# Respacing the wave-to-wave state recurrence across the inversion levels of the RWKV pair loop, on the tensor, vector and scalar engines

A Trainium2 kernel in raw Bass, reviewed for correctness before it was run.

## The reference

~~~python
import math
import jax
import jax.numpy as jnp
from jax import lax
import numpy as np
D_MODEL = 1024
BATCH = 1
SEQ = 1024
DEPTH = 2
DEC_BATCH = 1
DEC_SEQ = 64
PAST_LEN = 256
CHUNK = 64
HEAD_DIM = 64
D_MIX = D_MODEL
RMS_EPS = 1e-6
NEG_INF = -1e30
N_EVEN = (DEPTH + 1) // 2
N_ODD = DEPTH // 2
H_A = (D_MIX // 2) // HEAD_DIM
KVH_A = 2
G_A = H_A // KVH_A
WINDOW = 128
A_LEFT = WINDOW // CHUNK
A_KEEP = min(WINDOW, PAST_LEN)
T5_BUCKETS = 32
T5_MAX_DIST = 128
C_B = D_MIX // 2
H_B = C_B // HEAD_DIM
DECAY_LORA = 64
ICLR_LORA = 64
VRES_LORA = 32
GATE_LORA = 128
LNX_EPS = 64e-5
B_SPLITS = (C_B, DECAY_LORA, C_B, C_B, ICLR_LORA, GATE_LORA)
B_PROJ = sum(B_SPLITS)
H_C = (D_MIX // 2) // HEAD_DIM
C_LEFT = 8
C_KEEP = min(C_LEFT * CHUNK, PAST_LEN)
REL_CLIP = 128
C_D = D_MIX // 2
CONV_W = 31
LN_EPS = 1e-5
D_FF = -(-8 * D_MODEL // (3 * 256)) * 256
E_SPLITS = (H_A * HEAD_DIM, KVH_A * HEAD_DIM, KVH_A * HEAD_DIM, B_PROJ)
O_SPLITS = (H_C * HEAD_DIM, H_C * HEAD_DIM, H_C * HEAD_DIM, 2 * C_D)
E_IN = sum(E_SPLITS)
O_IN = sum(O_SPLITS)
kernel_name = 'hybrid_streaming_encoder_step'
def split_cols(p, sizes):
    return jnp.split(p, np.cumsum(sizes)[:-1].tolist(), axis=-1)
def rmsnorm(x, g):
    xf = x.astype(jnp.float32)
    y = xf * lax.rsqrt(jnp.mean(xf * xf, axis=-1, keepdims=True) + RMS_EPS)
    return (y * g.astype(jnp.float32)).astype(x.dtype)
def t5_bucket(rel):
    nb = T5_BUCKETS // 2
    exact = nb // 2
    n = np.abs(rel)
    nf = np.maximum(n, exact).astype(np.float32)
    large = exact + (np.log(nf / exact) / math.log(T5_MAX_DIST / exact) * (nb - exact)).astype(np.int32)
    return np.where(rel > 0, nb, 0) + np.where(n < exact, n, np.minimum(large, nb - 1))
def t5_bias(table, rel):
    b = table[jnp.asarray(t5_bucket(rel))]
    return jnp.moveaxis(b, -1, 0).reshape((KVH_A, G_A) + rel.shape).astype(jnp.float32)
def clipped_rel_bias(table, dist):
    idx = np.clip(dist, -REL_CLIP, REL_CLIP) + REL_CLIP
    return table[:, jnp.asarray(idx)][:, None].astype(jnp.float32)
def chunk_band(t, n_left):
    b, s = t.shape[:2]
    nc = s // CHUNK
    tp = jnp.pad(t, ((0, 0), (n_left * CHUNK, 0)) + ((0, 0),) * (t.ndim - 2))
    tc = tp.reshape((b, nc + n_left, CHUNK) + t.shape[2:])
    return jnp.concatenate([tc[:, o:o + nc] for o in range(n_left + 1)], axis=2)
def prompt_band_geometry(n_left, seq):
    nk = (n_left + 1) * CHUNK
    rel = np.arange(nk)[None, :] - n_left * CHUNK - np.arange(CHUNK)[:, None]
    kpos = (np.arange(seq // CHUNK)[:, None] - n_left) * CHUNK + np.arange(nk)[None, :]
    return rel, jnp.asarray(kpos >= 0)[:, None, None, None, :]
def sample_rel(keep, t):
    qpos = PAST_LEN + np.arange(t)
    kpos = np.concatenate([PAST_LEN - keep + np.arange(keep), PAST_LEN + np.arange(t)])
    return kpos[None, :] - qpos[:, None]
def attend(q, k, v, bias, mask, sink):
    s = jnp.einsum('...qhgd,...khd->...hgqk', q, k).astype(jnp.float32) * (HEAD_DIM ** -0.5) + bias
    if mask is not None:
        s = jnp.where(mask, s, NEG_INF)
    if sink is None:
        p = jax.nn.softmax(s, axis=-1)
    else:
        sk = sink.astype(jnp.float32)[..., None, None]
        m = jnp.maximum(jnp.max(s, axis=-1, keepdims=True), sk)
        e = jnp.exp(s - m)
        p = e / (jnp.sum(e, axis=-1, keepdims=True) + jnp.exp(sk - m))
    return jnp.einsum('...hgqk,...khd->...qhgd', p.astype(v.dtype), v)
def mixer_a(q, k, v, sink, t5_table, cache):
    b, t = q.shape[:2]
    q = q.reshape(b, t, KVH_A, G_A, HEAD_DIM)
    sk = sink.reshape(KVH_A, G_A)
    if cache is None:
        rel, valid = prompt_band_geometry(A_LEFT, t)
        qc = q.reshape(b, t // CHUNK, CHUNK, KVH_A, G_A, HEAD_DIM)
        o = attend(qc, chunk_band(k, A_LEFT), chunk_band(v, A_LEFT), t5_bias(t5_table, rel), valid, sk)
        new = (k[:, -WINDOW:], v[:, -WINDOW:])
    else:
        ck, cv = cache
        rel = sample_rel(ck.shape[1], t)
        kk = jnp.concatenate([ck.astype(k.dtype), k], axis=1)
        vv = jnp.concatenate([cv.astype(v.dtype), v], axis=1)
        o = attend(q, kk, vv, t5_bias(t5_table, rel), None, sk)
        new = (k, v)
    return o.reshape(b, t, H_A * HEAD_DIM), new
def mixer_c(q, k, v, rel_table, cache):
    b, t = q.shape[:2]
    q = q[:, :, :, None, :]
    if cache is None:
        rel, valid = prompt_band_geometry(C_LEFT, t)
        qc = q.reshape(b, t // CHUNK, CHUNK, H_C, 1, HEAD_DIM)
        o = attend(qc, chunk_band(k, C_LEFT), chunk_band(v, C_LEFT), clipped_rel_bias(rel_table, -rel), valid, None)
        new = (k[:, -C_LEFT * CHUNK:], v[:, -C_LEFT * CHUNK:])
    else:
        ck, cv = cache
        rel = sample_rel(ck.shape[1], t)
        kk = jnp.concatenate([ck.astype(k.dtype), k], axis=1)
        vv = jnp.concatenate([cv.astype(v.dtype), v], axis=1)
        o = attend(q, kk, vv, clipped_rel_bias(rel_table, -rel), None, None)
        new = (k, v)
    return o.reshape(b, t, H_C * HEAD_DIM), new
def rwkv7_scan(r, decay, k, v, a, bb, s0):
    def step(s, inp):
        r_t, w_t, k_t, v_t, a_t, b_t = inp
        sa = jnp.einsum('bhij,bhj->bhi', s, a_t)
        s = s * w_t[:, :, None, :] + sa[..., None] * b_t[:, :, None, :] + v_t[..., None] * k_t[:, :, None, :]
        return s, jnp.einsum('bhij,bhj->bhi', s, r_t)
    xs = tuple(jnp.moveaxis(z, 1, 0) for z in (r, decay, k, v, a, bb))
    s, ys = lax.scan(step, s0, xs)
    return jnp.moveaxis(ys, 0, 1), s
def mixer_b(pb, shift_prev, wkv0, v_first, mu, w0, w2, a0, a2, g2, kk_scale, k_a, r_k, lnx_w, lnx_b, vres):
    b, t, _ = pb.shape
    f32 = jnp.float32
    prev = jnp.concatenate([shift_prev[:, None].astype(pb.dtype), pb[:, :-1]], axis=1)
    xsh = pb + (prev - pb) * mu
    r, wd, k, v, ad, gd = split_cols(xsh, B_SPLITS)
    w = -jax.nn.softplus(-(w0 + jnp.tanh(wd) @ w2)) - 0.5
    a = jax.nn.sigmoid(a0 + ad @ a2)
    g = jax.nn.sigmoid(gd) @ g2
    if vres is None:
        v_first = v
    else:
        v0, v1, v2 = vres
        v = v + (v_first - v) * jax.nn.sigmoid(v0 + (v @ v1) @ v2)
    heads = lambda z: z.reshape(b, t, H_B, HEAD_DIM).astype(f32)
    kk = heads(k * kk_scale)
    kk = kk / jnp.maximum(jnp.sqrt(jnp.sum(kk * kk, axis=-1, keepdims=True)), 1e-12)
    kh = heads(k * (1 + (a - 1) * k_a))
    rh, vh, ah = heads(r), heads(v), heads(a)
    decay = jnp.exp(-jnp.exp(heads(w)))
    y, wkv = rwkv7_scan(rh, decay, kh, vh, -kk, kk * ah, wkv0.astype(f32))
    mean = jnp.mean(y, axis=-1, keepdims=True)
    var = jnp.mean(jnp.square(y - mean), axis=-1, keepdims=True)
    y = (y - mean) * lax.rsqrt(var + LNX_EPS) * lnx_w.reshape(H_B, HEAD_DIM).astype(f32) + lnx_b.reshape(H_B, HEAD_DIM).astype(f32)
    y = y + jnp.sum(rh * kh * r_k.astype(f32), axis=-1, keepdims=True) * vh
    out = y.reshape(b, t, C_B).astype(pb.dtype) * g
    return out, v_first, pb[:, -1], wkv
def mixer_d(pd, conv_prev, dw_w, dw_b, ln_g, ln_b):
    u = pd[..., :C_D] * jax.nn.sigmoid(pd[..., C_D:])
    b = u.shape[0]
    buf = jnp.zeros((b, CONV_W - 1, C_D), u.dtype) if conv_prev is None else conv_prev.astype(u.dtype)
    up = jnp.concatenate([buf, u], axis=1)
    z = lax.conv_general_dilated(up, dw_w[:, None, :].astype(u.dtype), window_strides=(1,), padding='VALID',
                                 dimension_numbers=('NWC', 'WIO', 'NWC'), feature_group_count=C_D) + dw_b
    zf = z.astype(jnp.float32)
    mean = jnp.mean(zf, axis=-1, keepdims=True)
    var = jnp.mean(jnp.square(zf - mean), axis=-1, keepdims=True)
    zn = (zf - mean) * lax.rsqrt(var + LN_EPS) * ln_g.astype(jnp.float32) + ln_b.astype(jnp.float32)
    return jax.nn.silu(zn).astype(u.dtype), up[:, -(CONV_W - 1):]
def swiglu(h, wg, wu, wd):
    return (jax.nn.silu(h @ wg) * (h @ wu)) @ wd
def setup_inputs(seed: int = 0) -> dict:
    key = jax.random.key(seed)
    keys = iter(jax.random.split(key, 48))
    def nrm(shape, scale=1.0, mean=0.0):
        return mean + scale * jax.random.normal(next(keys), shape, jnp.float32)
    def uni(shape, lo, hi):
        return jax.random.uniform(next(keys), shape, jnp.float32, lo, hi)
    NE, NO = N_EVEN, N_ODD
    return {
        'x_prompt': nrm((BATCH, SEQ, D_MODEL)),
        'x_sample': nrm((DEC_BATCH, DEC_SEQ, D_MODEL)),
        'cache_a_k': nrm((NE, DEC_BATCH, A_KEEP, KVH_A, HEAD_DIM)),
        'cache_a_v': nrm((NE, DEC_BATCH, A_KEEP, KVH_A, HEAD_DIM)),
        'state_b_wkv': nrm((NE, DEC_BATCH, H_B, HEAD_DIM, HEAD_DIM), 0.5),
        'state_b_shift': nrm((NE, DEC_BATCH, B_PROJ)),
        'cache_c_k': nrm((NO, DEC_BATCH, C_KEEP, H_C, HEAD_DIM)),
        'cache_c_v': nrm((NO, DEC_BATCH, C_KEEP, H_C, HEAD_DIM)),
        'state_d_conv': nrm((NO, DEC_BATCH, CONV_W - 1, C_D), 0.5),
        'norm_mix_g': nrm((DEPTH, D_MODEL), 0.05, 1.0),
        'norm_ffn_g': nrm((DEPTH, D_MODEL), 0.05, 1.0),
        'norm_final_g': nrm((D_MODEL,), 0.05, 1.0),
        't5_table': nrm((T5_BUCKETS, H_A), 0.5),
        'w_in_e': nrm((NE, D_MODEL, E_IN), D_MODEL ** -0.5),
        'w_out_e': nrm((NE, D_MIX, D_MODEL), D_MIX ** -0.5),
        'a_sink': nrm((NE, H_A), 0.5),
        'b_mu': uni((NE, B_PROJ), 0.0, 1.0),
        'b_w0': uni((NE, C_B), -6.0, -1.0),
        'b_w2': nrm((NE, DECAY_LORA, C_B), 0.1 * DECAY_LORA ** -0.5),
        'b_a0': nrm((NE, C_B), 0.1),
        'b_a2': nrm((NE, ICLR_LORA, C_B), ICLR_LORA ** -0.5),
        'b_g2': nrm((NE, GATE_LORA, C_B), GATE_LORA ** -0.5),
        'b_kk': nrm((NE, C_B), 0.05, 0.85),
        'b_ka': nrm((NE, C_B), 0.05, 1.0),
        'b_rk': nrm((NE, H_B, HEAD_DIM), 0.1),
        'b_lnx_w': nrm((NE, C_B), 0.05, 1.0),
        'b_lnx_b': nrm((NE, C_B), 0.02),
        'b_v0': nrm((NE - 1, C_B), 0.1),
        'b_v1': nrm((NE - 1, C_B, VRES_LORA), C_B ** -0.5),
        'b_v2': nrm((NE - 1, VRES_LORA, C_B), VRES_LORA ** -0.5),
        'w_in_o': nrm((NO, D_MODEL, O_IN), D_MODEL ** -0.5),
        'w_out_o': nrm((NO, D_MIX, D_MODEL), D_MIX ** -0.5),
        'c_rel_table': nrm((NO, H_C, 2 * REL_CLIP + 1), 0.5),
        'd_dw_w': nrm((NO, CONV_W, C_D), CONV_W ** -0.5),
        'd_dw_b': nrm((NO, C_D), 0.02),
        'd_ln_g': nrm((NO, C_D), 0.05, 1.0),
        'd_ln_b': nrm((NO, C_D), 0.02),
        'ffn_w_gate': nrm((DEPTH, D_MODEL, D_FF), D_MODEL ** -0.5),
        'ffn_w_up': nrm((DEPTH, D_MODEL, D_FF), D_MODEL ** -0.5),
        'ffn_w_down': nrm((DEPTH, D_FF, D_MODEL), D_FF ** -0.5),
    }
def reference(x_prompt, x_sample, cache_a_k, cache_a_v, state_b_wkv, state_b_shift,
              cache_c_k, cache_c_v, state_d_conv,
              norm_mix_g, norm_ffn_g, norm_final_g, t5_table,
              w_in_e, w_out_e, a_sink,
              b_mu, b_w0, b_w2, b_a0, b_a2, b_g2, b_kk, b_ka, b_rk, b_lnx_w, b_lnx_b,
              b_v0, b_v1, b_v2,
              w_in_o, w_out_o, c_rel_table, d_dw_w, d_dw_b, d_ln_g, d_ln_b,
              ffn_w_gate, ffn_w_up, ffn_w_down):
    xs = [x_prompt, x_sample]
    v_first = [None, None]
    st = [[[] for _ in range(7)] for _ in range(2)]
    for i in range(DEPTH):
        j = i // 2
        for gi in range(2):
            x = xs[gi]
            b, t = x.shape[:2]
            h = rmsnorm(x, norm_mix_g[i])
            if i % 2 == 0:
                q, k, v, pb = split_cols(h @ w_in_e[j], E_SPLITS)
                cache = None if gi == 0 else (cache_a_k[j], cache_a_v[j])
                oa, (nk, nv) = mixer_a(q.reshape(b, t, H_A, HEAD_DIM), k.reshape(b, t, KVH_A, HEAD_DIM),
                                       v.reshape(b, t, KVH_A, HEAD_DIM), a_sink[j], t5_table, cache)
                if gi == 0:
                    shift0 = jnp.zeros((b, B_PROJ), x.dtype)
                    wkv0 = jnp.zeros((b, H_B, HEAD_DIM, HEAD_DIM), jnp.float32)
                else:
                    shift0, wkv0 = state_b_shift[j], state_b_wkv[j]
                vres = None if j == 0 else (b_v0[j - 1], b_v1[j - 1], b_v2[j - 1])
                ob, v_first[gi], nshift, nwkv = mixer_b(pb, shift0, wkv0, v_first[gi], b_mu[j], b_w0[j], b_w2[j],
                                                        b_a0[j], b_a2[j], b_g2[j], b_kk[j], b_ka[j], b_rk[j],
                                                        b_lnx_w[j], b_lnx_b[j], vres)
                x = x + jnp.concatenate([oa, ob], axis=-1) @ w_out_e[j]
                for s_list, val in zip(st[gi][0:4], (nk, nv, nwkv, nshift)):
                    s_list.append(val)
            else:
                q, k, v, pd = split_cols(h @ w_in_o[j], O_SPLITS)
                cache = None if gi == 0 else (cache_c_k[j], cache_c_v[j])
                oc, (nk, nv) = mixer_c(q.reshape(b, t, H_C, HEAD_DIM), k.reshape(b, t, H_C, HEAD_DIM),
                                       v.reshape(b, t, H_C, HEAD_DIM), c_rel_table[j], cache)
                conv_prev = None if gi == 0 else state_d_conv[j]
                od, nconv = mixer_d(pd, conv_prev, d_dw_w[j], d_dw_b[j], d_ln_g[j], d_ln_b[j])
                x = x + jnp.concatenate([oc, od], axis=-1) @ w_out_o[j]
                for s_list, val in zip(st[gi][4:7], (nk, nv, nconv)):
                    s_list.append(val)
            h = rmsnorm(x, norm_ffn_g[i])
            xs[gi] = x + swiglu(h, ffn_w_gate[i], ffn_w_up[i], ffn_w_down[i])
    y_prompt = rmsnorm(xs[0], norm_final_g)
    y_sample = rmsnorm(xs[1], norm_final_g)
    (pak, pav, pbw, pbs, pck, pcv, pdc), (sak, sav, sbw, sbs, sck, scv, sdc) = [[jnp.stack(s) for s in g] for g in st]
    return (y_prompt, y_sample, pak, pav, pbw, pbs, pck, pcv, pdc, sak, sav, sbw, sbs, sck, scv, sdc)
_drawn_inputs = setup_inputs
def setup_inputs(seed=0):
    import zlib
    import numpy as np
    out = dict(_drawn_inputs(seed))
    spreads = {}
    factors = {'a_sink': 58.725,
     'b_w2': 8.0,
     'b_lnx_b': 6.496,
     'd_dw_b': 3.829,
     'd_ln_g': 2.726,
     'd_ln_b': 7.669,
     'c_rel_table': 3.034}
    for name, (base, spread) in spreads.items():
        noise = np.random.default_rng([zlib.crc32(name.encode()), seed]).standard_normal(out[name].shape)
        drawn = base * np.exp(spread * noise) if base else spread * noise
        out[name] = jnp.asarray(drawn.astype(out[name].dtype))
    for name, factor in factors.items():
        out[name] = (out[name] * factor).astype(out[name].dtype)
    return out
~~~

## The kernel before

This version passed the check below.

Parts that the change does not touch are left out, as marked.

~~~python
from contextlib import ExitStack
import numpy as np
import concourse.bass as bass
from concourse import mybir
F32 = mybir.dt.float32
F32R = mybir.dt.float32r
ACT = mybir.ActivationFunctionType
ALU = mybir.AluOpType
AX = mybir.AxisListType.X
ds = bass.ds
P = 128
D = 1024
KT = D // P
SEQ = 1024
DEC = 64
NT = SEQ + DEC
CHUNK = 64
HD = 64
PAIRS = 4
GROUPS = [(0, 384), (384, 384), (768, 320)]
NG = len(GROUPS)
DFF = 2816
FT = DFF // P
HID = 6
FFN_GROUPS = [(0, FT % HID)] + [(k, HID) for k in range(FT % HID, FT, HID)]
NPB = 14
PBW = 1 + SEQ + 1 + DEC
W1 = PBW - 1
G3 = W1 // 3
WP = W1 - DEC + P
BLOCKS = 9
WAVE = 3
SLOTS = 3
TURN_LAG, VALUE_LAG = 2, 3
TAPS_CONV, TAPS_ATT = 5, 6
LEVELS = 6
C_CACHE = 256
NEG = -1e30
RMS_EPS = 1e-6
LNX_EPS = 64e-5
LN_EPS = 1e-5
DECAY = float(np.exp(-0.5))
TAPS = 31
N_CONST = 17 * 16
UW = 2 * (TAPS - 1) + NT
ZW = UW - (TAPS - 1)
VEC_A, VEC_C = 384, 768
# ... lines 48 to 77 left out
def trunk(nc, d):
    ctx = ExitStack()
    with ctx:
        def at(name, shape, offset, dt=F32):
            return nc.alloc_sbuf_tensor_at(name, shape, dt, offset=offset, align_bytes=4)
        def sem(name):
            return ctx.enter_context(nc.semaphore(name))
# ... lines 85 to 163 left out
        tm += [[at(f"tm1{b}", [P, 4, P], tm1 + 16 * P * b if b < 2 else zc0 + 24 * HD) for b in range(WAVE)]]
        assert tm1 + 2 * 16 * P <= spare_end and 6 * HD + 4 * P <= VEC_A + VEC_C
        wz = const("wz", [P, 2, WAVE, 2, HD])
        r_eff = const("r_eff", [P, WAVE, 2, CHUNK])
# ... lines 168 to 201 left out
        PS = ctx.enter_context(nc.psum_tensor("PS", [P, 8, 512], F32))
        x_home = nc.dram_tensor("x_home", (P, KT, NT), F32, kind="Internal").ap()
        vec_rows = [nc.dram_tensor(f"vec_rows{i}", (8, P, n), F32, kind="Internal") for i, n in enumerate((VEC_A, VEC_C))]
# ... lines 205 to 230 left out
        S_IN = [0, 2 + 2 * len(FFN_GROUPS)]
# ... lines 232 to 239 left out
        def pe_tile(pe, n, slot, kn, hi, lo, before=None):
            pe.wait_ge(sm["w_hi_ready"], n + 1)
            pe.wait_ge(sm["w_lo_ready"], n + 1)
            for g, (c0, cn) in enumerate(GROUPS):
                if not (isinstance(n, int) and n < 2):
                    pe.wait_ge(sm["evac_done"], n * NG + (g + 1 - 2 * NG))
                if before:
# ... lines 247 to 285 left out
        def sp_tile(sp, s, slot, i):
            name, _, kn, first = stages[s]
            n = i + bases[s]
            if not (isinstance(n, int) and n < 2):
                sp.wait_ge(sm["w_lo_ready"], n - 1)
            src = d[name][i + first, :, :, :] if not name.startswith("w_d") else d[name][i, :, first:first + kn, :]
# ... lines 292 to 301 left out
        def act_hi(act, j, slot, base, kn):
            act.wait_ge(w_loaded[slot], j * 16 + (base // 2 + 1) * 16)
            if not (isinstance(j, int) and base + 2 * j < 2):
                act.wait_ge(sm["product_done"], j * (2 * NG) + (base + slot - 1) * NG)
            act.activation(w_hi[slot][:, 0:kn, :], w_raw[slot][:, 0:kn, :], ACT.Copy).then_inc(sm["w_hi_ready"], 1)
# ... lines 307 to 375 left out
        POOL_SQ = 3
# ... lines 377 to 409 left out
        PC = SEQ - GROUPS[-1][0]
# ... lines 411 to 498 left out
        def dve_hidden(dve, s, layer, k0, kn):
            def tile(j):
# ... lines 501 to 506 left out
                for g, (c0, cn) in enumerate(GROUPS):
# ... lines 508 to 511 left out
                    dve.wait_ge(sm["gate_ready"], j * NG + (gate_first(layer) + k0 * NG + g + 1))
                    if not (isinstance(j, int) and v0 + g < 2):
                        dve.wait_ge(sm["hid_lo_ready"], j * NG + (v0 + g - 1))
                    dve.tensor_tensor(hid_t[:, g % 2, 0:cn], up_t[:, g % 2, 0:cn], gate_t[:, g, 0:cn],
# ... lines 516 to 550 left out
        def concat_source(layer, i, g):
            c0, cn = GROUPS[g]
            if i >= 4 and layer == 0:
                t = pb[:, 4 + i, :]
                if g < NG - 1:
# ... lines 556 to 577 left out
        TM_BANKS = (0, 2, 1)
        PHASES = ((None, 0), (0, 1), (1, 2), (2, None))
# ... lines 580 to 584 left out
        def rwkv_act(act):
# ... lines 586 to 588 left out
                if p is not None:
                    act.wait_ge(sm["low_done"], 2 * p + 1)
                    act.activation(thirds(bonus[:, 0:W1]), PS[:, 3:6, 0:G3], ACT.Sigmoid, bias=rc[:, 1:2])\
                       .then_inc(sm["sg_ready"], 1)
                    act.wait_ge(sm["low_done"], 2 * p + 2)
                    act.activation(thirds(at_rt[:, 0, 0:W1]), PS[:, 0:3, 0:G3], ACT.Sigmoid, bias=rc[:, 0:1])\
                       .then_inc(sm["sg_ready"], 1)
                    act.wait_ge(sm["cum_ready"], p + 1)
                    act.activation(at_rt[:, 1, 0:W1], kt_[:, 0:W1], ACT.Exp, scale=-DECAY).then_inc(sm["exp_ready"], 1)
                    act.activation(pinv[:, 0:W1], kt_[:, 0:W1], ACT.Exp, scale=DECAY).then_inc(sm["exp_ready"], 1)
                    act.activation(at_rt[:, 0, 0:W1], at_rt[:, 0, 0:W1], ACT.Exp, scale=-DECAY)\
                       .then_inc(sm["exp_ready"], 1)
                if f is not None:
                    act.wait_ge(sm["var_read"], f + 1)
                    act.activation(y_var[:, :], y_var[:, :], ACT.Ln).then_inc(sm["log_ready"], 1)
                    act.wait_ge(sm["log_ready"], (p if p is not None else PAIRS) + f + 1)
                    act.activation(y_var[:, :], y_var[:, :], ACT.Exp, scale=-0.5).then_inc(sm["vroot_ready"], 1)
                if p is not None:
                    act.wait_ge(sm["ss_read"], p + 1)
                    act.activation(kt_[:, 0:W1], kt_[:, 0:W1], ACT.Ln).then_inc(sm["log_ready"], 1)
                    act.wait_ge(sm["log_ready"], 1 if f is None else p + f + 2)
                    act.activation(kt_[:, 0:W1], kt_[:, 0:W1], ACT.Exp, scale=-0.5).then_inc(sm["root_ready"], 1)
            def phase(m, back, front):
                qb = None if back is None else 3 * m + back
                qf = None if front is None else 3 * m + front
                def store_y():
                    act.wait_ge(sm["yb_done"], qb + 1)
                    for blk, n, c0 in wave_runs(back):
                        ins = act.activation(
                            at_rt[:, 1, c0:c0 + n * P].rearrange("p (b a c) -> p b a c", a=2, c=CHUNK),
                            PS[:, 6:8, blk * CHUNK:(blk + n) * CHUNK].rearrange("p a (b c) -> p b a c", c=CHUNK),
                            ACT.Copy)
                    ins.then_inc(sm["y_stored"], 1)
                if front is not None:
                    for blk in range(WAVE):
                        act.wait_ge(sm["tm_done"], 3 * qf + (blk + 1))
                        act.activation(tm[front % 2][blk][:, :, :], PS[:, TM_BANKS[blk], :].rearrange("p (a b) -> p a b", a=4),
                                       ACT.Copy).then_inc(sm["tm_ready"], 1)
                if back is not None:
                    act.wait_ge(sm["mh_done"], qb + 1)
                    act.activation(h_all[:, :, :].rearrange("p (b a) c -> p b a c", a=2),
                                   PS[:, 4:6, WAVE * HD:2 * WAVE * HD].rearrange("p a (b c) -> p b a c", c=HD),
                                   ACT.Copy).then_inc(sm["hbd_ready"], 1)
                if front is None:
                    store_y()
                    return
                act.wait_ge(sm["akv_done"], qf + 1)
                act.activation(akv[front % 2][:, :, :, :].rearrange("p h b c -> p (h b c)"), PS[:, 1, 0:6 * HD],
                               ACT.Copy).then_inc(sm["akv_ready"], 1)
                for l in range(LEVELS - 1):
                    for h in range(2):
                        act.wait_ge(sm["y_done"], 10 * qf + (2 * l + h + 1))
                        act.activation(y_sb[:, h, :, :].rearrange("p b c -> p (b c)"),
                                       PS[:, 2 * h, 0:WAVE * CHUNK], ACT.Copy).then_inc(sm["ysb_ready"], 1)
                    if l == 3 and back is not None:
                        store_y()
            def waves(m):
                for back, front in PHASES:
                    phase(m, back, front)
            over_pairs(between, waves)
        def rwkv_pool(pool):
            pool.wait_ge(sm["rw_loaded"], 48)
            pool.wait_ge(sm["gated"], 1)
            def between(p, f):
                if p is None:
                    return
                if f is not None:
                    pool.wait_ge(sm["tm_done"], 9 * p)
                pool.tensor_copy(v_cur[:, 0:W1], pb[:, ds(p + 4, 1), 1:PBW].rearrange("p a c -> p (a c)"))\
                    .then_inc(sm["r_staged"], 1)
                pool.tensor_copy(wa2_cur[:, :], wa2[:, ds(p * P, P)]).then_inc(sm["r_staged"], 1)
                pool.tensor_copy(rc[:, :], rw_par[:, ds(p, 1), :].rearrange("p a c -> p (a c)"))\
                    .then_inc(sm["r_staged"], 1)
                pool.wait_ge(sm["r_staged"], 3 * p + 3)
                pool.wait_ge(sm["gated"], p + 1)
                pool.tensor_tensor(rc_end[:, :], rc[:, :], ones[:, 0:9], ALU.mult).then_inc(sm["end_staged"], 1)
                pool.tensor_copy(g2_cur[:, :], g2[:, ds(p * P, P)]).then_inc(sm["end_staged"], 1)
            def waves(m):
                for w in range(3):
                    q = 3 * m + w
                    if q:
                        pool.wait_ge(sm["mbd_ready"], q)
                    pool.wait_ge(sm["x_init"], 2 * q + 2)
                    pool.tensor_tensor(m_diag[:, :, :], eye[:, :].unsqueeze(1).broadcast_to([P, 2 * WAVE, CHUNK]),
                                       decay_end[:, 2 * WAVE * w:2 * WAVE * (w + 1)].unsqueeze(2)
                                       .broadcast_to([P, 2 * WAVE, CHUNK]), ALU.mult).then_inc(sm["mdiag_ready"], 1)
            over_pairs(between, waves)
        def rwkv_pe(pe):
            pe.wait_ge(sm["squashed"], 2)
            def spread(lhs, rows, rhs, bank):
                for g in range(3):
                    last = pe.matmul(PS[:, bank + g, 0:G3], lhs, rhs[rows, g * G3:(g + 1) * G3],
                                     start=True, stop=True)
                return last
            def between(p, f):
                low = pb[:, 12, 1:PBW]
                if f is not None:
                    pe.wait_ge(sm["y_stored"], 3 * f + 4)
                    spread(head_ones[:, :], slice(0, P), at_rt[:, 1, 0:W1], 0).then_inc(sm["mean_done"], 1)
                    pe.wait_ge(sm["s_new"], 17 * f + 17)
                if p is not None:
                    pe.wait_ge(sm["r_staged"], 3 * p + 3)
                    spread(wa2_cur[HD:P, :], halves[1], low, 3).then_inc(sm["low_done"], 1)
                if f is not None:
                    pe.wait_ge(sm["yc_ready"], f + 1)
                if p is not None:
                    spread(wa2_cur[0:HD, :], halves[0], low, 0).then_inc(sm["low_done"], 1)
                    pe.wait_ge(sm["sg_ready"], 2 * p + 1)
                if f is not None:
                    spread(head_ones[:, :], slice(0, P), y_var, 3).then_inc(sm["var_done"], 1)
# ... lines 699 to 809 left out
            def inside(w, q):
                s, t = sa[w % 2], tm[w % 2]
                for b in range(WAVE):
# ... lines 813 to 816 left out
                    for p, h in quads:
                        pe.matmul(PS[halves[h], 6 + p, to], wz[halves[p], h, b, 1, :], s[halves[p], h, b, 1, :],
                                  start=False, stop=False, skip_group_check=True)
            def state(m, w, c):
                if c == 0:
                    pe.wait_ge(sm["mbd_ready"], 3 * m + w + 1)
# ... lines 823 to 826 left out
                    last = pe.matmul(PS[r, 4, 0:HD], m_all[r, c, :], s_all[r, c, :], start=True, stop=True)
                last.then_inc(sm["s_done"], 1)
            def outside(m, w):
                pe.wait_ge(sm["s_new"], 17 * m + (6 * w + 5))
                for b in range(WAVE):
                    for p in range(2):
                        for r in halves:
                            last = pe.matmul(PS[r, 6 + p, b * CHUNK:(b + 1) * CHUNK], s_all[r, 2 * b + p, :],
                                             r_eff[r, b, p, :], start=False, stop=True, skip_group_check=True)
                last.then_inc(sm["yb_done"], 1)
            def phase(m, back, front):
                qb = None if back is None else 3 * m + back
                qf = None if front is None else 3 * m + front
                steps = 2 * WAVE if back != 2 else 2 * WAVE - 1
                if front is not None:
                    pe.wait_ge(sm["hat_ready"], qf + 1)
                    if back is not None:
                        pe.wait_ge(sm["ysb_ready"], 10 * qb + 10)
                    token_major(front, 0)
                    token_major(front, 1)
                if back is not None:
                    pe.wait_ge(sm["akv_ready"], qb + 1)
                    solved(back, qb, 0)
                if front is not None:
                    token_major(front, 2)
                if back is not None:
                    solved(back, qb, 1)
                if front is not None:
                    pe.wait_ge(sm["tm_ready"], 3 * qf + 2)
                    intra(front, 0)
                if back is not None:
                    pe.wait_ge(sm["wz_ready"], 2 * qb + 2)
                    pe.wait_ge(sm["y_stored"], qb + 1)
                    effective(back, qb)
                if front is not None:
                    pe.wait_ge(sm["tm_ready"], 3 * qf + 3)
                    intra(front, 1)
                if back is not None:
                    transfer(back, qb)
                if front is not None:
                    pe.wait_ge(sm["sa_ready"], 3 * qf + 1)
                    intra(front, 2)
                if back is not None:
                    pe.wait_ge(sm["r_ready"], qb + 1)
                    inside(back, qb)
                if front is None:
                    for c in range(steps):
                        state(m, back, c)
                    outside(m, back)
                    return
                pe.wait_ge(sm["sa_ready"], 3 * qf + 3)
                values_in(front, qf)
                for l in range(LEVELS - 1):
                    level_left(qf, l)
                    if back is not None and 2 * l < steps:
                        state(m, back, 2 * l)
                    if l == 0:
                        pe.wait_ge(sm["akv_ready"], qf + 1)
                    level_right(qf, l)
                    if back is not None and 2 * l + 1 < steps:
                        state(m, back, 2 * l + 1)
                    if back is not None and l == 2:
                        outside(m, back)
            over_pairs(between, waves)
        def rwkv_dve(dve, chain):
            for t in (at_rt[:, :, W1:WP], kt_[:, W1:WP], bt_[:, W1:WP], bonus[:, W1:WP], v_cur[:, W1:WP],
                      decay_end[:, :]):
                dve.memset(t, 0.0)
            dve.wait_ge(sm["rw_loaded"], 48)
            chain(dve.tensor_scalar(rw_par[:, :, 7:8], rw_par[:, :, 3:4], -1.0, 1.0, ALU.mult, ALU.add))
            dve.memset(s_all[:, :, :], 0.0).then_inc(sm["gated"], 1)
            dve.memset(r_eff[:, :, :, :], 0.0).then_inc(sm["y_stored"], 1)
            def between(p, f):
                T0, T2, T1 = at_rt[:, 0, 0:W1], at_rt[:, 1, 0:W1], kt_[:, 0:W1]
                T3, T4, T5, T6 = pinv[:, 0:W1], bonus[:, 0:W1], kk_[:, 0:W1], bt_[:, 0:W1]
                def tile(i):
                    return pb[:, ds(i, 1), 1:PBW].rearrange("p a c -> p (a c)")
                def tile_thirds(i):
                    return pb[:, ds(i, 1), 1:PBW].rearrange("p a (g c) -> p (a g) c", g=3)
                if f is not None:
                    dve.wait_ge(sm["mean_done"], f + 1)
                    chain(dve.scalar_tensor_tensor(thirds(y_mid), PS[:, 0:3, 0:G3], -1.0 / HD, thirds(T2),
                                                   ALU.mult, ALU.add))
                    dve.tensor_tensor(y_var[:, :], y_mid[:, :], y_mid[:, :], ALU.mult).then_inc(sm["yc_ready"], 1)
                if p is not None:
                    dve.wait_ge(sm["sg_ready"], 2 * p + 2)
                    for c in range(SEQ // CHUNK + 1):
                        c0 = c * CHUNK if c < SEQ // CHUNK else W1 - DEC
                        n = chain.step(dve.tensor_tensor_scan(kt_[:, c0:c0 + CHUNK], ones[:, 0:CHUNK],
                                                              at_rt[:, 0, c0:c0 + CHUNK], 0.0, ALU.mult, ALU.add))
                    n = chain.step(dve.memset(kt_[:, SEQ:W1 - DEC], 0.0))
                    chain.wait(n)
                    dve.tensor_tensor(T0, T1, T0, ALU.subtract).then_inc(sm["cum_ready"], 1)
                    kk_step = chain.step(dve.tensor_scalar(T5, tile(p), rc[:, 2:3], None, ALU.mult))
                if f is not None:
                    dve.wait_ge(sm["var_done"], f + 1)
                    dve.tensor_scalar(thirds(y_var), PS[:, 3:6, 0:G3], 1.0 / HD, LNX_EPS, ALU.mult, ALU.add)\
                       .then_inc(sm["var_read"], 1)
                if p is not None:
                    chain.wait(kk_step)
                    dve.wait_ge(sm["exp_ready"], 3 * p + 3)
                    dve.tensor_tensor(T1, T5, T5, ALU.mult).then_inc(sm["ksq_ready"], 1)
                if p is not None:
                    dve.wait_ge(sm["ss_done"], p + 1)
                    dve.tensor_scalar(thirds(T1), PS[:, 0:3, 0:G3], 1e-24, None, ALU.max).then_inc(sm["ss_read"], 1)
                if f is not None:
                    dve.wait_ge(sm["vroot_ready"], f + 1)
                    end = chain.step(dve.tensor_tensor(y_mid[:, :], y_mid[:, :], y_var[:, :], ALU.mult))
                if p is not None:
                    dve.wait_ge(sm["root_ready"], p + 1)
                    kk_step = chain.step(dve.tensor_tensor(T5, T5, T1, ALU.mult))
                if f is not None:
                    dve.wait_ge(sm["end_staged"], 2 * f + 2)
                    chain.wait(end)
                    end = chain.step(dve.tensor_scalar(y_mid[:, :], y_mid[:, :], rc_end[:, 5:6], rc_end[:, 6:7],
                                                       ALU.mult, ALU.add))
                if p is not None:
# ... lines 944 to 981 left out
            def phase(m, back, front):
                qb = None if back is None else 3 * m + back
                qf = None if front is None else 3 * m + front
                steps = 2 * WAVE if back != 2 else 2 * WAVE - 1
                def read_intra(b):
                    bank = 2 if b % 2 == 0 else 0
# ... lines 988 to 992 left out
                def bt_mask(l):
                    dve.tensor_tensor(bt_level[:, l, :, :], s[:, :, :, 5, :].rearrange("p h b c -> p (h b) c"),
                                      level_mask[:, l:l + 1, :].broadcast_to([P, 2 * WAVE, CHUNK]), ALU.mult)\
                        .then_inc(sm["bt_ready"], 1)
                def new_state(c):
                    dve.wait_ge(sm["s_done"], 17 * m + (6 * back + c + 1))
                    to = 2 * WAVE if back == 2 and c == 3 else c + 1
                    dve.tensor_tensor(s_all[:, to, :], PS[:, 4, 0:HD], h_all[:, c, :], ALU.add)\
                       .then_inc(sm["s_new"], 1)
                if front is not None:
                    s = sa[front % 2]
                if back is not None:
                    for h in range(2):
                        dve.wait_ge(sm["wz_done"], 2 * qb + (h + 1))
                        dve.tensor_copy(wz[:, h, :, :, :].rearrange("p b a c -> p (b a c)"), PS[:, 4 + h, 0:WAVE * P])\
                           .then_inc(sm["wz_ready"], 1)
                    if back == 0:
                        ins = dve.memset(s_all[:, 0, :], 0.0)
                    else:
                        dve.wait_ge(sm["y_stored"], 3 * m + (back + 1))
                        dve.wait_ge(sm["s_new"], 17 * m + 6 * back)
                        ins = dve.tensor_copy(s_all[:, 0, :], s_all[:, 2 * WAVE, :])
                    if back == 2:
                        ins = dve.tensor_copy(s_all[:, 4, :], state_in[:, ds(m, 1), :].rearrange("p a c -> p (a c)"))
                    ins.then_inc(sm["s_init"], 1)
                if front is not None:
                    read_intra(0)
                if back is not None:
                    dve.wait_ge(sm["reff_done"], qb + 1)
                    for blk, n, c0 in wave_runs(back):
                        ins = dve.tensor_tensor(
                            r_eff[:, blk:blk + n, :, :],
                            PS[:, 6:8, blk * CHUNK:(blk + n) * CHUNK].rearrange("p a (b c) -> p b a c", c=CHUNK),
                            at_rt[:, 1, c0:c0 + n * P].rearrange("p (b a c) -> p b a c", a=2, c=CHUNK), ALU.add)
                    ins.then_inc(sm["r_ready"], 1)
                if front is not None:
                    read_intra(1)
                    read_intra(2)
                    dve.wait_ge(sm["sa_ready"], 3 * qf + 3)
                    bt_mask(0)
                    eyes = eye[:, :].unsqueeze(1).broadcast_to([P, WAVE, CHUNK])
                    for h in range(2):
                        dve.tensor_tensor(xx[:, h, 0, :, :], s[:, h, :, 4, :], eyes, ALU.add)
                        dve.tensor_tensor(xx[:, h, 1, :, :], s[:, h, :, 0, :], eyes, ALU.add)\
                           .then_inc(sm["x_init"], 1)
                if back is not None:
                    dve.wait_ge(sm["mh_done"], qb + 1)
                    dve.wait_ge(sm["mdiag_ready"], qb + 1)
                    dve.wait_ge(sm["hbd_ready"], qb + 1)
                    dve.tensor_tensor(m_all[:, :, :].rearrange("p (b a) c -> p b a c", a=2),
                                      PS[:, 4:6, 0:WAVE * HD].rearrange("p a (b c) -> p b a c", c=HD),
                                      m_diag[:, :, :].rearrange("p (b a) c -> p b a c", a=2), ALU.add)\
                       .then_inc(sm["mbd_ready"], 1)
                if front is None:
                    for c in range(steps):
                        new_state(c)
                    dve.wait_ge(sm["s_new"], 17 * m + 17)
                    for i, slot in enumerate((2 * WAVE, 2 * WAVE - 1)):
                        dve.tensor_copy(state_out[:, i, ds(m, 1), :].rearrange("p a c -> p (a c)"),
                                        s_all[:, slot, :]).then_inc(sm["state_ready"], 1)
                    return
                bt_mask(1)
                for l in range(LEVELS - 1):
                    if 0 < l < LEVELS - 2:
                        bt_mask(l + 1)
                    if back is not None and 2 * l < steps:
                        new_state(2 * l)
                    for h in range(2):
                        dve.wait_ge(sm["xprod_done"], 10 * qf + (2 * l + h + 1))
                        products = slice(WAVE * CHUNK, 2 * WAVE * CHUNK)
                        if l < LEVELS - 2:
                            dst = xx[:, h, :, :, :].rearrange("p a b c -> p a (b c)")
                            ins = dve.tensor_tensor(dst, PS[:, 2 * h:2 * h + 2, products], dst, ALU.add)
                        else:
                            dst = xx[:, h, 1, :, :].rearrange("p b c -> p (b c)")
                            ins = dve.tensor_tensor(dst, PS[:, 2 * h + 1, products], dst, ALU.add)
                        ins.then_inc(sm["xadd"], 1)
                    if back is not None and 2 * l + 1 < steps:
                        new_state(2 * l + 1)
                    if l == 3 and front < 2:
                        dve.wait_ge(sm["tm_done"], 3 * qf + 3)
                        hats(front + 1)
            def waves(m):
                hats(0)
                for back, front in PHASES:
                    phase(m, back, front)
            over_pairs(between, waves)
        STEPS = PAIRS * BLOCKS
        QN = NT // 4
        MEAN_STEP, VAR_STEP = 16, 24
        def shape_of(cfg, b):
            if b < BLOCKS - 1:
                n = min(b + 1, cfg["nb"])
                return P, n, 0, n * P
            return DEC, 0, cfg["cache"], cfg["cache"] * P + DEC
        def key_blocks(cfg, b):
            rows, own, cached, width = shape_of(cfg, b)
            if own:
                return [(h, i, P) for h in range(2) for i in range(own)]
            return [(h, i, P) for h in range(2) for i in range(cached)] + [(h, cached, DEC) for h in range(2)]
        def turns_through(cfg, n):
            return sum((len(key_blocks(cfg, i % BLOCKS)) + 3) // 4 for i in range(n))
        def each_step(*parts):
            for t in range(STEPS + max(lag for _, lag in parts)):
                for part, lag in parts:
                    if 0 <= t - lag < STEPS:
                        part(t - lag)
        def att_pe(pe, cfg):
            mem, nb, se = cfg["mem"], cfg["nb"], cfg["sems"]
            if cfg["sink"]:
                for bank in range(4):
                    pe.matmul(PS[:, bank, nb * P:nb * P + 1], ident[:, :], x0_mask[:, 0:1], start=True, stop=True)
            def scores(n):
                m, b = divmod(n, BLOCKS)
                rows, own, cached, width = shape_of(cfg, b)
                if b == BLOCKS - 1 and m == 0:
                    pe.wait_ge(sm["cache_loaded"], cfg["caches"])
                if cfg["norm"]:
                    norm_sums(n)
                if n >= cfg["score_sets"]:
                    pe.wait_ge(se["max_ready"], 2 * (n - cfg["score_sets"]) + 2)
                if own:
                    parts = [(lambda h, c0, cn: cfg["keys"](m)[halves[h], (b + 1 - own) * P + c0:(b + 1 - own) * P + c0 + cn],
                              cfg["first_col"](own), width)]
                else:
                    parts = [(lambda h, c0, cn: cfg["k_cache"](m)[halves[h], c0:c0 + cn], 0, cached * P),
                             (lambda h, c0, cn: cfg["keys"](m)[halves[h], SEQ + c0:SEQ + c0 + cn], cached * P, DEC)]
                for src, to, count in parts:
                    for c0 in range(0, count, 512):
                        cn = min(512, count - c0)
                        for h in range(2):
                            col = cfg["score_bank"](n, h) * 512 + to + c0
                            last = pe.matmul(PS[0:rows, col // 512, col % 512:col % 512 + cn],
                                             cfg["q"](m)[halves[h], b * P:b * P + rows], src(h, c0, cn),
                                             start=True, stop=True)
                last.then_inc(se["sc_done"], 1)
            def norm_sums(n):
# ... lines 1130 to 1147 left out
            def turn_v(n):
                m, b = divmod(n, BLOCKS)
                if cfg["shared_v"] and m:
                    return
                rows = P if b < BLOCKS - 1 else DEC
# ... lines 1153 to 1158 left out
            def turn(n):
# ... lines 1160 to 1164 left out
                for i, (h, kb, keys) in enumerate(blocks):
                    if i == 0 or h != blocks[i - 1][0]:
                        pe.wait_ge(se["diag_ready"], 2 * n + h + 1)
                    if i % 4 == 0 and k + i // 4 >= 3:
                        pe.wait_ge(se["pt_ev"], k + i // 4 - 2)
                    last = pe.matmul(PS[0:keys, 4 + (k + i // 4) % 3, (i % 4) * P:(i % 4) * P + rows],
# ... lines 1171 to 1198 left out
        def att_act(act, cfg):
# ... lines 1200 to 1211 left out
            def evac(n):
# ... lines 1213 to 1216 left out
                for c0 in range(0, len(blocks), 4):
                    act.wait_ge(se["pt_done"], k + c0 // 4 + 1)
                    if c0 == 0 and n >= 2:
                        act.wait_ge(se["pv_done"], n - 1)
                    piece = blocks[c0:c0 + 4]
# ... lines 1222 to 1231 left out
        def att_dve(dve, cfg, taps=None):
# ... lines 1233 to 1243 left out
            def soft_scores(n):
# ... lines 1245 to 1249 left out
                first, end = cfg["soft_cols"](own, width)
                if b == 0 and m == 0:
                    masks(0)
                if b == 0:
                    dve.wait_ge(sm["mask_ready"], cfg["masks"] + m + 1)
                if b == 4 and m + 1 < PAIRS:
                    masks(m + 1)
                dve.wait_ge(se["sc_done"], n + 1)
# ... lines 1258 to 1292 left out
            def stage_v(n):
                m, b = divmod(n, BLOCKS)
                if cfg["shared_v"] and m:
                    return
                rows = P if b < BLOCKS - 1 else DEC
# ... lines 1298 to 1306 left out
        TAP_LIST = [(m, t) for m in range(PAIRS) for t in range(TAPS)]
        def conv_taps(dve, chain):
            state = {"next": 0, "last": None}
            def run(count, tiles=PAIRS):
                for _ in range(count):
                    if state["next"] == len(TAP_LIST) or TAP_LIST[state["next"]][0] >= tiles:
                        return
                    m, t = TAP_LIST[state["next"]]
                    state["next"] += 1
                    if state["last"]:
                        chain.wait(state["last"])
                    else:
                        dve.wait_ge(sm["u_edge"], 1)
# ... lines 1320 to 1327 left out
                    else:
                        for a, b, z0 in ((0, SEQ, 0), (ZW - DEC, ZW, SEQ)):
                            ins = dve.scalar_tensor_tensor(z_buf[:, m, z0:z0 + b - a], u_buf[:, m, t + a:t + b], weight,
                                                           zc[:, a:b], ALU.mult, ALU.add)
                    state["last"] = chain.step(ins)
                    if state["next"] == len(TAP_LIST):
                        chain.wait(state["last"])
                        dve.memset(up_t[:, 0, 0:1], 0.0).then_inc(sm["z_ready"], 1)
            return run
# ... lines 1337 to 1480 left out
        def _(act):
# ... lines 1482 to 1495 left out
            def ffn(layer, groups, norm, h):
# ... lines 1497 to 1499 left out
                for n, (sg, sd, k0, kn) in enumerate(groups):
                    act_hidden(act, sg, layer, k0, kn)
                    last = n == len(groups) - 1 and layer == 0
                    act_stage(act, sd, (lambda j, slot: act_h(act, 2, 3, [(2 * j + slot, g) for g in range(NG)]))
                              if last else None)
# ... lines 1505 to 1568 left out
        def _(dve):
# ... lines 1570 to 1589 left out
            def ffn(layer, groups, norm, h):
# ... lines 1591 to 1593 left out
                for n, (sg, sd, k0, kn) in enumerate(groups):
                    dve_hidden(dve, sg, layer, k0, kn)
                    last = n == len(groups) - 1 and layer == 0
                    dve_residual(dve, sd, (lambda i: dve_h(dve, 2, 3, [(i, g) for g in range(NG)],
                                                           i * NG + 3 * KT * NG)) if last else None)
# ... lines 1599 to 1649 left out
HEAD_ORDER = [0, 4, 1, 5, 2, 6, 3, 7]
# ... lines 1651 to 1692 left out
OUTPUTS = {"out_y": (P, KT, NT), "out_akv": (P, 2, 192), "out_state": (P, 2, PAIRS, HD), "out_shift": (P, 2, NPB),
           "out_ckv": (P, 8, 576), "out_conv": (P, 4, 2, TAPS - 1)}
def kernel(**inputs):
# ... lines 1696 to 1699 left out
    for name, v in lay_out({k: np.asarray(v) for k, v in inputs.items()}).items():
        arrays[f"in_{name}"] = np.ascontiguousarray(v)
        d[name] = nc.dram_tensor(f"in_{name}", v.shape, F32, kind="ExternalInput").ap()
    for name, shape in OUTPUTS.items():
        d[name] = nc.dram_tensor(name, shape, F32, kind="ExternalOutput").ap()
# ... lines 1705 to 1721 left out
~~~

## The change

In a fused phase, the six state steps of wave `back` run in the gaps of the five doubling levels of wave `front`. Two steps per level are replaced by one, placed between `level_left` and `level_right`. The sixth step, the `outside` product and `store_y` move behind the level loop. This gives each state round trip between PE and DVE from one level to the next a full level to hide in, and spreads the steps inside the loop evenly.

~~~diff
--- before.py
+++ after.py
@@ -639,10 +639,10 @@
                     for h in range(2):
                         act.wait_ge(sm["y_done"], 10 * qf + (2 * l + h + 1))
                         act.activation(y_sb[:, h, :, :].rearrange("p b c -> p (b c)"),
                                        PS[:, 2 * h, 0:WAVE * CHUNK], ACT.Copy).then_inc(sm["ysb_ready"], 1)
-                    if l == 3 and back is not None:
-                        store_y()
+                if back is not None:
+                    store_y()
             def waves(m):
                 for back, front in PHASES:
                     phase(m, back, front)
             over_pairs(between, waves)
@@ -877,17 +877,16 @@
                 pe.wait_ge(sm["sa_ready"], 3 * qf + 3)
                 values_in(front, qf)
                 for l in range(LEVELS - 1):
                     level_left(qf, l)
-                    if back is not None and 2 * l < steps:
-                        state(m, back, 2 * l)
+                    if back is not None:
+                        state(m, back, l)
                     if l == 0:
                         pe.wait_ge(sm["akv_ready"], qf + 1)
                     level_right(qf, l)
-                    if back is not None and 2 * l + 1 < steps:
-                        state(m, back, 2 * l + 1)
-                    if back is not None and l == 2:
-                        outside(m, back)
+                if back is not None:
+                    state(m, back, steps - 1)
+                    outside(m, back)
             over_pairs(between, waves)
         def rwkv_dve(dve, chain):
             for t in (at_rt[:, :, W1:WP], kt_[:, W1:WP], bt_[:, W1:WP], bonus[:, W1:WP], v_cur[:, W1:WP],
                       decay_end[:, :]):
@@ -1054,10 +1053,10 @@
                 bt_mask(1)
                 for l in range(LEVELS - 1):
                     if 0 < l < LEVELS - 2:
                         bt_mask(l + 1)
-                    if back is not None and 2 * l < steps:
-                        new_state(2 * l)
+                    if back is not None:
+                        new_state(l)
                     for h in range(2):
                         dve.wait_ge(sm["xprod_done"], 10 * qf + (2 * l + h + 1))
                         products = slice(WAVE * CHUNK, 2 * WAVE * CHUNK)
                         if l < LEVELS - 2:
@@ -1066,13 +1065,13 @@
                         else:
                             dst = xx[:, h, 1, :, :].rearrange("p b c -> p (b c)")
                             ins = dve.tensor_tensor(dst, PS[:, 2 * h + 1, products], dst, ALU.add)
                         ins.then_inc(sm["xadd"], 1)
-                    if back is not None and 2 * l + 1 < steps:
-                        new_state(2 * l + 1)
                     if l == 3 and front < 2:
                         dve.wait_ge(sm["tm_done"], 3 * qf + 3)
                         hats(front + 1)
+                if back is not None:
+                    new_state(steps - 1)
             def waves(m):
                 hats(0)
                 for back, front in PHASES:
                     phase(m, back, front)
~~~

## The check

The check is the build for the chip, then a run in the instruction-level simulator with its race detector on. The run must end, and the outputs must be finite and agree with the reference within bounds. The ways it can end:

A. it passes
B. a data race: two accesses to the same memory (SBUF, PSUM or DRAM) that nothing orders, a PSUM bank conflict among them
C. a semaphore race: a wait that different increments can meet, or an increment or clear that is not ordered with a wait and can change what the wait sees
D. deadlock or hang: instructions wait on each other for ever, whether the build finds the cycle, the simulator stops, or the run times out
E. NaN or inf turns up in an output or on the way
F. wrong values: finite, but they differ from the reference by more than the check allows
G. a read of memory that was never written or still holds another tile's data, or an access out of bounds
H. the build refuses the kernel: no space, an operand or instruction that the hardware rules do not allow, or a check of the builder such as low-precision accumulation
I. the chip stops the program with an error

## The review, before the run

**Counts.** Fused phases have `back` 0 or 1, so `steps` is 6. The loop runs `state(m, back, l)` for l = 0..4 and then `state(m, back, steps - 1)`, which is c = 5. DVE mirrors this with `new_state(l)` and `new_state(steps - 1)`. That gives six `s_done` and six `s_new` per fused phase, and 6 + 6 + 5 = 17 per pair as before. Safe.

**Deadlock.**
- DVE at level l waits for `state(l)`, which PE issues before `level_right(l)`. That state needs `new_state(l-1)`, one DVE level earlier.
- `outside` needs `s_new` at 17m+6w+5, which `new_state(4)` reaches inside the loop.
- `store_y` follows the last `y_sb` copy on ACT. The next phase's `ysb_ready` wait is therefore met before ACT blocks on `yb_done`.
- `bt_mask(l + 1)` still precedes each level that needs it.
- No cycle is visible.

**Buffers.**
- `s_all`: DVE rewrites slot 0 only after `y_stored` at 3m+back+1, which follows `outside`. It also waits `s_new` at 17m+6·back before copying slot 6. Safe.
- `h_all`: ACT overwrites it after `mh_done`. `transfer` runs behind `pe.wait_ge(sm["wz_ready"], 2 * qb + 2)`, and DVE issues those copies after `new_state(5)`. Safe.
- `m_all`: rewritten after the next `mh_done`, so after every earlier state matmul on PE. Safe.
- Banks 6 and 7: `effective` waits `y_stored` at qb+1, so it follows the later `store_y`. Safe.
- `at_rt`: `store_y` writes the columns of `back`, while `hats(front + 1)` concerns another wave. Low risk.

**Least trusted place: PSUM bank 4 across the phase boundary.**
`state(5)` writes `PS[r, 4, 0:HD]`, and `new_state(5)` on DVE reads `PS[:, 4, 0:HD]`. In the next phase `solved(back, qb, 0)` writes bank 4 again. DVE's evacuation `PS[:, 4 + h, 0:WAVE * P]` shows that the product covers columns 0..383, which include 0..63.

In the old order `new_state(5)` ran at l = 2. DVE signalled the `xadd` of levels 3 and 4 after it, so any PE wait on those `xadd` values also proved that bank 4 had been read. No explicit wait was needed.

In the new order `new_state(5)` follows both `xadd` increments of l = 4, so it is the last DVE instruction of the phase. The waits PE passes before `solved(..., 0)` are:
- `outside`: `s_new` ≥ 17m+6w+5. For w = 0 that is five increments, and `new_state(5)` supplies the sixth.
- `hat_ready`: raised by `hats(front + 1)` at l = 3, before `new_state(5)`.
- `ysb_ready` ≥ 10·qb+10 and `akv_ready`: raised by ACT, neither depending on `new_state(5)`.
- `solved` itself must need the finished `xx`, so at most `xadd` 10·qb+10, which is also before `new_state(5)`.

The body of `solved` is not shown. It receives `(back, qb, h)` and no `m`, while the functions that form `17 * m` thresholds, `state` and `outside`, receive `m`. A hidden `s_new` wait is therefore unlikely. The `between` code does wait `s_new` at 17f+17 before `spread(..., 3)` reuses banks 3 to 5, so that boundary remains guarded.

DVE's first increments after `new_state(5)` are `wz_ready`, and those wait for `solved`. They cannot order it.

The tightest case is phase (1, 2) into (2, None). There is no `token_major` there, so only the twelve `outside` matmuls separate `state(5)` from `solved`. DVE meanwhile has two 192-column-per-bank adds to do before it reads bank 4. This is a write after an unordered read of the same bytes. The Trainium skill's PSUM page also warns that a TensorE write and a VectorE read on one bank and quadrant collide.

**Numerics, shapes and start flags** are otherwise unchanged. Wrong values could follow if the overwrite wins, but the race detector should object first.

Chances: A 9%, B 82%, C 2%, D 3%, E 0.5%, F 2%, G 0.5%, H 0.5%, I 0.5%.

Forecast: B.

## The result

The version failed with a data race.

~~~text
PsumBankConflict: PSUM bank conflict (core 0): PE WRITE(PS) and the earlier DVE READ(PS) both use PSUM bank 4, partitions 0-31, and nothing orders them: the earlier instruction is DVE instruction #270 and engine PE is only synchronized with DVE instructions through #268. Two engines may not access one 2048-byte PSUM bank within the same 32-partition quadrant at the same time, reads included and whether or not their bytes overlap (here partitions 0-127 on DVE and 0-63 on PE): the bank is one single-ported RAM per partition and the hardware does not arbitrate. On trn2 the NEFF runs to completion and NRT reports TRAINIUM_NC_ERROR_TYPE_PSUM_COLLISION (NRT_EXEC_COMPLETED_WITH_ERR, code 1004), a colliding read can return corrupted data and a colliding Activation or DVE write is mostly dropped; measured for every pairing of a PE write, an Activation read or write and a DVE read or write in one block, clean across quadrants and across banks. Order the two with a semaphore wait, or put them on different banks. (neuron-cc's scheduler fences such pairs, in a pass concourse does not run; Tile serializes the accesses to each PSUM bank.)
Prior Instruction I-18166 : DVE TensorTensor wait:S[s_done]>=6 out=[dt.float32@s_all_117_set+384:[[448, 128], [1, 64]]] in=[dt.float32@PS_set+2048:[[4096, 128], [1, 64]], dt.float32@h_all_116_set+320:[[384, 128], [1, 64]]] op=AluOpType.add  update:S[s_new]++1
Current Instruction I-1969 :  PE Matmult wait:S[xadd]>=19 out=[dt.float32@PS_set+2048:[[4096, 64], [1, 64]]] in=[dt.float32@tm10_109_set:[[512, 64], [1, 64]], dt.float32@xx_101_set+192:[[768, 64], [1, 64]]] start_tensor_calc=True stop_tensor_calc=True tile_size=(64, 64) tile_position=(0, 0) 
~~~

## The repair

A later version passed the same check. Against the failing version:

~~~diff
--- before.py
+++ after.py
@@ -840,18 +840,20 @@
                 steps = 2 * WAVE if back != 2 else 2 * WAVE - 1
                 if front is not None:
                     pe.wait_ge(sm["hat_ready"], qf + 1)
                     if back is not None:
                         pe.wait_ge(sm["ysb_ready"], 10 * qb + 10)
                     token_major(front, 0)
                     token_major(front, 1)
                 if back is not None:
                     pe.wait_ge(sm["akv_ready"], qb + 1)
+                    if qb:
+                        pe.wait_ge(sm["s_new"], 17 * m + 6 * back)
                     solved(back, qb, 0)
                 if front is not None:
                     token_major(front, 2)
                 if back is not None:
                     solved(back, qb, 1)
                 if front is not None:
                     pe.wait_ge(sm["tm_ready"], 3 * qf + 2)
                     intra(front, 0)
                 if back is not None:
~~~

## Why

**The two instructions.** The message identifies both sides by their operands.

- The DVE TensorTensor writes `s_all_117_set+384`. That is slot 6 of 64-column slots, so `to = c + 1` gives c = 5. Its second input `h_all_116_set+320` is index 5 of 64, which agrees. Its wait `S[s_done]>=6` is `17 * m + (6 * back + c + 1)` with m = 0 and back = 0. It is therefore `new_state(5)` of wave 0, run after the level loop of phase (0, 1) in the first pair.
- The PE Matmult writes `PS_set+2048`, which is bank 4, column 0 (4 × 512). It reads `tm10_109_set`, the first block of `tm[1]`, and `xx_101_set+192`, which is `xx[:, 0, 1]`. Wave 1 uses `tm[1]`, so this fits `solved(back, qb, 0)` with back = 1 in phase (1, 2). The body of `solved` is left out above, so the match rests on these operands and on its call site.

**What PE knew.** Each fused phase, and the opening phase (None, 0), raises `xadd` ten times. The value 19 is therefore the h = 0 add at l = 4 of phase (0, 1). After the change DVE runs `new_state(4)`, the h = 0 add, the h = 1 add and `new_state(steps - 1)`. A wait on `xadd` at 19 leaves exactly two later DVE instructions in that phase. That is the tool's gap between "through #268" and "#270".

The one printed wait on DVE's state steps between that `state` call and `solved` is in `outside`. It asks for `s_new` at 17m + 6w + 5, which is 5 here, and `new_state(5)` supplies the sixth increment. Nothing later on PE's path to `solved` covers it.

**Why it passed before.** The old loop ran `new_state(2 * l + 1)` at l = 2, so `new_state(5)` stood ahead of the adds of levels 3 and 4. The wait on `xadd` at 19 then proved, as a side effect, that bank 4 had been read. The line

`new_state(steps - 1)`

placed after the loop removed that cover, and no wait replaced it.

**The repair.** The added line is

`pe.wait_ge(sm["s_new"], 17 * m + 6 * back)`

before `solved(back, qb, 0)`. For m = 0, back = 1 it asks for 6, which is the increment attached to `new_state(5)` of wave 0. For back = 2 it asks for 12, which is the same step of wave 1. The increment belongs to the reading instruction, so PE's write follows the completed read. This cures the fault and does not merely silence the check.

For back = 0 and m > 0 it asks for 17m, which the `s_new` wait in `between` at `17 * f + 17` already demands, as far as the printed lines show. The guard `if qb:` skips only a wait for 0.

The wait adds no cycle in the printed lines, and the repaired version ran to its end. PE issues `state(m, back, steps - 1)` and all of `level_right` in the previous phase, before it reaches `solved`.

The moves of `store_y` and `outside`, and the spacing of steps 0 to 4, have no part in the fault. The repair keeps them all.

**Not settled.** The report names only the first conflict. By the same arithmetic, phase (1, 2) into (2, None) had the same gap, but the failing run does not show it. How often the two accesses would really meet in time is not shown either.

## On a chip

Yes, it could do harm: the Trainium skill's PSUM page says a TensorE write and a VectorE read on one bank and quadrant at once raise a collision error (status 1004) and can return wrong data. Here the bytes are also the same in partitions 0 to 63, so by the code an early PE write could put the `solved` product, with `h_all` added, into `s_all` slot 6, which is copied to slot 0 for the next wave. Whether the timing on a chip would bring the two together is not shown.

## The review in hindsight

The review was right, both in letter and in cause. The deciding step was asking what had ordered the bank 4 read before the change: "DVE signalled the `xadd` of levels 3 and 4 after it, so any PE wait on those `xadd` values also proved that bank 4 had been read." It then listed the PE waits before `solved(..., 0)` and what raises each. It found the highest possible one, "at most `xadd` 10·qb+10", still ahead of `new_state(5)`. For qb = 1 that bound is 20, and the message shows 19.

Where the body of `solved` was left out, it inferred from the missing `m` argument that an `s_new` wait inside was unlikely. The message bears that out.

One omission, not an error: it worked out the boundary from (1, 2) into (2, None) as the tightest case and did not say that (0, 1) into (1, 2) comes first. The conflict was reported at that first boundary. Its `at_rt` line, "Low risk", was also left without column numbers, though nothing in the result turns on it.

## What to carry to other kernels

When a step is moved later on one engine, list every wait on other engines that used to cover it by accident because its increment came after the step. On an engine that completes its instructions in order, an increment on a later instruction can cover the earlier ones, but only while that order stands; a later DMA's increment need not give such cover for an earlier DMA. For a PSUM bank written in turn by two products, find the wait that proves the last read of the old one before the first write of the new one, and count its value at each phase boundary. If the only cover is another buffer's semaphore, add a wait on the reader's own semaphore.
